# A change to a kernel

A Trainium2 kernel in raw Bass. Each change is traced through the code before it is run; then its result is given, and at the end why.

## The inputs

From the reference program:

~~~python
D_MODEL = 1024
BATCH = 1
SEQ = 128
DEPTH = 1
DEC_BATCH = 1
DEC_SEQ = 512
PAST_LEN = 256
GRID_W = 64
HG_WIDTH = D_MODEL // 2
HG_DK = 128
HG_HEADS = HG_WIDTH // HG_DK
HG_DV = HG_WIDTH // HG_HEADS
HY_WIDTH = D_MODEL - HG_WIDTH
N_IN = 5 * HG_WIDTH + 3 * HY_WIDTH
CHUNK = 64
CONV_W = 3
D_FF = 2816
HY_BANDS = 16
HY_EMB = 1 + 2 * HY_BANDS
HY_ORDER = 64
HY_TARGET = 1e-2
HY_FAST = 0.3
HY_SLOW = 1.5
EPS = 1e-6
kernel_name = "hybrid_hgrn2_hyena_diffusion_step"
F32 = jnp.float32
_drawn_inputs = setup_inputs
def setup_inputs(seed: int = 0) -> dict:
    key = jax.random.key(seed)
    ks = jax.random.split(key, 32)
    n = lambda k, s, sc: jax.random.normal(k, s, F32) * sc
    D = D_MODEL
    return {
        "x_prompt": n(ks[0], (BATCH, SEQ, D), 1.0),
        "x_sample": n(ks[1], (DEC_BATCH, DEC_SEQ, D), 1.0),
        "state_hgrn": n(ks[2], (DEC_BATCH, DEPTH, 2, HG_HEADS, HG_DK, HG_DV), 0.5),
        "c": n(ks[3], (DEC_BATCH, D), 1.0),
        "c_ctx": n(ks[4], (D,), 1.0),
        "w_in": n(ks[5], (DEPTH, D, N_IN), D ** -0.5),
        "w_out": n(ks[6], (DEPTH, D, D), D ** -0.5),
        "ada_w": n(ks[7], (DEPTH, D, 6 * D), 0.5 * D ** -0.5),
        "ada_b": n(ks[8], (DEPTH, 6 * D), 0.02),
        "norm1_w": 1.0 + n(ks[9], (DEPTH, D), 0.05),
        "norm2_w": 1.0 + n(ks[10], (DEPTH, D), 0.05),
        "hg_lb_fwd": n(ks[11], (DEPTH, HG_WIDTH), 1.0),
        "hg_lb_bwd": n(ks[12], (DEPTH, HG_WIDTH), 1.0),
        "hg_norm_w": 1.0 + n(ks[13], (DEPTH, HG_WIDTH), 0.05),
        "hy_conv_w": n(ks[14], (DEPTH, CONV_W, 3 * HY_WIDTH), 0.6),
        "hy_w1": n(ks[15], (DEPTH, HY_EMB, HY_ORDER), HY_EMB ** -0.5),
        "hy_b1": n(ks[16], (DEPTH, HY_ORDER), 0.1),
        "hy_freq1": 1.0 + n(ks[17], (DEPTH, HY_ORDER), 0.05),
        "hy_w2": n(ks[18], (DEPTH, HY_ORDER, HY_ORDER), HY_ORDER ** -0.5),
        "hy_b2": n(ks[19], (DEPTH, HY_ORDER), 0.1),
        "hy_freq2": 1.0 + n(ks[20], (DEPTH, HY_ORDER), 0.05),
        "hy_w3": n(ks[21], (DEPTH, HY_ORDER, 2 * HY_WIDTH), HY_ORDER ** -0.5),
        "hy_d": n(ks[22], (DEPTH, HY_WIDTH), 1.0),
        "hy_norm_w": 1.0 + n(ks[23], (DEPTH, HY_WIDTH), 0.05),
        "ffn_w_up": n(ks[24], (DEPTH, D, 2 * D_FF), D ** -0.5),
        "ffn_conv_w": n(ks[25], (DEPTH, CONV_W, 2 * D_FF), 0.6),
        "ffn_w_down": n(ks[26], (DEPTH, D_FF, D), D_FF ** -0.5),
        "final_norm_w": 1.0 + n(ks[27], (D,), 0.05),
    }
def setup_inputs(seed=0):
    import zlib
    import numpy as np
    out = dict(_drawn_inputs(seed))
    spreads = {}
    factors = {'state_hgrn': 8.0,
     'norm2_w': 4.025,
     'hg_norm_w': 8.0,
     'hy_b1': 8.0,
     'hy_freq1': 8.0,
     'hy_b2': 7.586,
     'hy_freq2': 8.0,
     'hy_norm_w': 5.827}
    for name, (base, spread) in spreads.items():
        noise = np.random.default_rng([zlib.crc32(name.encode()), seed]).standard_normal(out[name].shape)
        drawn = base * np.exp(spread * noise) if base else spread * noise
        out[name] = __import__('jax').numpy.asarray(drawn.astype(out[name].dtype))
    for name, factor in factors.items():
        out[name] = (out[name] * factor).astype(out[name].dtype)
    return out
~~~

## The kernel

This version passes the check below. Parts that the changes do not touch are left out, as marked.

~~~python
import math
from contextlib import ExitStack
import numpy as np
import concourse.bass as bass
from concourse import mybir
F32 = mybir.dt.float32
F32R = mybir.dt.float32r
U32 = mybir.dt.uint32
U8 = mybir.dt.uint8
ALU = mybir.AluOpType
ACT = mybir.ActivationFunctionType
P = 128
D = 1024
KD = D // P
TS, TP = 512, 128
T = TS + TP
NT = T // P
HT = T // 2
GRID = 64
ROWS = TS // GRID
PADROW = GRID + 1
PADS = ROWS * PADROW
CONV = PADS + TP
PAD = CONV + 2
HEADS = 4
HW = 512
NC = HW // P
F = 2816
NF = F // P
NHID = 64
# ... lines 31 to 34 left out
UNIT = 1024
RAW = 2
RAWS = 3
SPLITS = 3
ROUNDS = [(0, 8), (8, 8), (16, 6)]
VEC = {}
# ... lines 41 to 45 left out
    VEC[_name] = _at
    _at += _n
NVEC = _at
TILES, _hy = [], 0
# ... lines 50 to 53 left out
TILES += [("hy", _i) for _i in range(_hy, 3 * NC)]
STEPS = 12
FIRST_STEP = 9
DIAG, LEVEL0, KTURN, KV, OUT, NORM = 0, 1, 8, 9, 10, 11
def tile_column(tile):
    kind, i = tile
# ... lines 60 to 66 stand in the diff
SLOT_WOUT = SLOT_ADA2 + ADA2
SLOT_ADA3 = SLOT_WOUT + WOUT
SLOT_FFN = SLOT_ADA3 + ADA3
ADA_SLOTS = [*range(ADA1), *range(SLOT_ADA2, SLOT_WOUT), *range(SLOT_ADA3, SLOT_FFN)]
# ... lines 71 to 73 left out
    for _n in range(2):
        SLOT_UNITS += [min(4, _nf - f) // 2 for f in range(0, _nf, 4)]
NSLOT = len(SLOT_UNITS)
# ... lines 77 to 84 stand in the diff
    def token_major(pairs, name, value):
        nonlocal plain
        for _ in range(pairs - 1):
# ... lines 88 to 95 stand in the diff
    for _, nf in ROUNDS:
        out.extend(("half_made", 2 * (t + i) + 2) for i in range(2 * nf))
        t += 2 * nf
        for _ in range(2):
            down += NT
            token_major(nf // 2, "down_made", down)
# ... lines 102 to 139 left out
def ap(t, offset, dims):
    base = t[:]
    return bass.AP(tensor=base.tensor, offset=offset, ap=[base.ap[0], *[list(d) for d in dims]])
def build(nc, io):
    ctx = ExitStack()
    def sb(stack, name, shape, dt=F32):
        return stack.enter_context(nc.sbuf_tensor(name, [P, *shape], dt))
    sems = {}
    def sem(name):
        if name not in sems:
            sems[name] = ctx.enter_context(nc.semaphore(name))
        return sems[name]
    with ctx:
        raw = sb(ctx, "raw", [RAWS, RAW * UNIT])
        w_hi = sb(ctx, "w_hi", [SPLITS, UNIT], F32R)
        w_lo = sb(ctx, "w_lo", [SPLITS, UNIT], F32R)
        h_hi = sb(ctx, "h_hi", [KD, T], F32R)
        h_lo = sb(ctx, "h_lo", [KD, T], F32R)
        vec = sb(ctx, "vec", [NVEC])
        ident = sb(ctx, "ident", [P])
# ... lines 160 to 165 stand in the diff
        stat = sb(ctx, "stat", [3, 2, NT])
        knorm = sb(ctx, "knorm", [2, 2 * NC])
        mid = ExitStack()
        kspec = sb(mid, "kspec", [2, 2, 2, HW])
        kspec_p = sb(mid, "kspec_p", [2, HW])
# ... lines 171 to 184 left out
        row_e = sb(early, "row_e", [2, HW])
        part = sb(early, "part", [2, HW])
        early.close()
        o_hg = sb(mid, "o_hg", [NC, T])
        x2 = sb(mid, "x2", [NC, CONV])
# ... lines 190 to 194 left out
        KK = sb(hg, "KK", [2, T])
# ... lines 196 to 198 left out
        QQ = sb(hg, "QQ", [2, T])
# ... lines 200 to 202 left out
        ktok = sb(hg, "ktok", [2, 4, P])
# ... lines 204 to 214 left out
        U = sb(hy, "U", [2, 2, 2, HW])
# ... lines 216 to 218 left out
        sq = sb(hy, "sq", [CONV])
        row_h = sb(hy, "row_h", [2, HW])
# ... lines 221 to 227 left out
        norm2 = ExitStack()
        xn = sb(norm2, "xn", [NT, D])
        hf2 = sb(norm2, "hf2", [2, T])
        row_l = sb(norm2, "row_l", [2, HW])
# ... lines 232 to 238 left out
        ps = ctx.enter_context(nc.psum_tensor("ps", [P, 8, 512], F32))
        def v(name, i=0, n=1):
            return vec[:, VEC[name] + i:VEC[name] + i + n]
# ... lines 242 to 245 left out
            def link(ins, name=None):
                name = name or own
                count[name] = count.get(name, 0) + 1
                ins.then_inc(sem(name), 1)
                eng.wait_ge(sem(name), count[name])
# ... lines 251 to 257 left out
        units_before = [sum(SLOT_UNITS[i] for i in range(s + 1) if not IS_ADA[i]) for s in range(NSLOT)]
        NH = 2 * len(TILES)
        def half_bank(n):
# ... lines 261 to 269 stand in the diff
            return 6 if j and j % 2 else 4
        def x_rows(i):
            return io["x_sample"][0][i * P:(i + 1) * P, :] if i < TS // P else io["x_prompt"][0]
        block = ctx.enter_context(nc.Block())
        @block.sync
        def _(eng):
            def load(dst, src, name):
                eng.dma_start(dst, src).then_inc(sem(name), 16)
            def slot(s):
                if s >= RAWS:
                    o = s - RAWS
                    if IS_ADA[o]:
                        eng.wait_ge(sem("ada_used"), ada_before[o])
                    else:
                        eng.wait_ge(sem("hi_ready"), units_before[o])
                        eng.wait_ge(sem("lo_ready"), units_before[o])
                n = SLOT_UNITS[s] * UNIT
                load(raw[:, s % RAWS, 0:n], io["slots"][s, :, 0:n], f"raw_in{s % RAWS}")
            def store_state(h):
                eng.wait_ge(sem("new_states"), h + 1)
                load(io["new_state"][0, 0].rearrange("d h k w -> h k d w")[h], newst[:, :, :], "stored")
# ... lines 291 to 308 left out
            slot(ADA1)
            eng.wait_ge(sem("h_split"), KD)
            eng.wait_ge(sem("kspec_ready"), 5)
            load(ap(QQ, 0, [(P, LEVELS), (1, P)]).bitcast(U32), io["masks"], "ld_hg")
            load(eyes[:, :], io["diag"], "ld_hg")
# ... lines 314 to 321 stand in the diff
            store_state(HEADS - 1)
            eng.wait_ge(sem("head_steps"), (HEADS - 1) * STEPS + OUT + 1)
            load(itab[:, :, :, :, :], io["itab"], "ld_itab")
# ... lines 325 to 332 stand in the diff
            for s in range(SLOT_WOUT + 2, NSLOT):
                slot(s)
            for i in range(NT):
                eng.wait_ge(sem("y_ready"), i + 1)
                dst = io["y_sample"][0][i * P:(i + 1) * P, :] if i < TS // P else io["y_prompt"][0]
                load(dst, x1[:, i, :], "stored")
            eng.wait_ge(sem("stored"), 16 * (NT + HEADS))
        @block.scalar
        def _(eng):
            link = linker(eng, "act_own")
            A = nc.scalar.activation
            def split_hi(n):
                if n >= NU:
                    return
                s, u = UNITS[n]
                arrived(eng, s)
                if n >= SPLITS:
                    unit_free(eng, n - SPLITS)
                A(w_hi[:, n % SPLITS, :], raw[:, s % RAWS, u * UNIT:(u + 1) * UNIT],
                  ACT.Copy).then_inc(sem("hi_ready"), 1)
            def spread(src, pad, half, name):
                if half == 0:
                    A(pad[:, 1:1 + 5 * PADROW].rearrange("p (r c) -> p r c", c=PADROW)[:, :, 0:GRID],
                      src.rearrange("p (r c) -> p r c", c=GRID), ACT.Copy).then_inc(sem(name), 1)
# ... lines 357 to 360 left out
            def ada_row(b):
                eng.wait_ge(sem("ada_used"), 2 * b + 2)
                if b >= 2:
                    eng.wait_ge(sem("ada_cols"), b - 1)
                A(ADA_ROWS[b][0:2, b % 2, :], ps[0:2, ROW_BANK[b], :], ACT.Copy).then_inc(sem("ada_row"), 1)
# ... lines 366 to 410 left out
            eng.wait_ge(sem("gain_ready"), 1)
            def take_odd(n):
                cs = n % 2
# ... lines 414 to 416 left out
                A(part[:, cs, :], ps[:, 4 + 2 * cs + 1, :], ACT.Copy).then_inc(sem("kodd"), 1)
            for k in range(KD):
                modulate(0, k)
                if k == 4:
# ... lines 421 to 432 stand in the diff
                    if j:
                        eng.wait_ge(sem("head_steps"), h * STEPS + j)
                    A(kc[:, j % 2, :], ap(KK, 0, [(2 << j, T >> (j + 1)), (T + (1 << j), 2), (1, 1 << j)]),
                      ACT.Copy).then_inc(sem("kc_ready"), 1)
                if j == KTURN:
                    eng.wait_ge(sem("head_steps"), h * STEPS + KTURN + 1)
                    A(ktok[:, :, :, :], banks(4, 2 * 512), ACT.Copy).then_inc(sem("ktok_ready"), 1)
                if j == OUT:
                    eng.wait_ge(sem("head_steps"), h * STEPS + OUT + 1)
                    A(o_hg[:, h, :], banks(6), ACT.Square).then_inc(sem("osq_ready"), 1)
                if j == NORM:
                    eng.wait_ge(sem("head_steps"), h * STEPS + NORM + 1)
                    A(o_hg[:, h, :], banks(4), ACT.Sqrt, scale=1.0 / P, bias=eps[:, :]).then_inc(sem("rms_ready"), 1)
            for n in range(NH):
                kind, i = TILES[n // 2]
# ... lines 448 to 455 stand in the diff
                        eng.wait_ge(sem("head_steps"), (i - 1) * STEPS + DIAG + 1)
                    A(qs[:, c0:c0 + HT], src, ACT.Silu).then_inc(sem("half_free"), 1)
                elif kind == "g":
                    if i >= 2:
                        eng.wait_ge(sem("heads_done"), i - 1)
                    A(gs[:, i % 2, c0:c0 + HT], src, ACT.Silu).then_inc(sem("half_free"), 1)
                elif kind in ("ff", "fb"):
# ... lines 463 to 467 left out
                    A(KK[:, 1 - d, c0:c0 + HT], src, ACT.Sigmoid, scale=-1.0).then_inc(sem("half_free"), 1)
# ... lines 469 to 476 left out
            def take_u(i):
                eng.wait_ge(sem("u_turned"), i + 1)
                A(ut[:, i, :], ps[:, i % 4, :], ACT.Copy).then_inc(sem("ut_ready"), 1)
# ... lines 480 to 487 left out
            eng.wait_ge(sem("stored"), 16 * HEADS)
            for m in range(2):
                for cs in range(2):
# ... lines 491 to 494 left out
                    A(prod[:, cs, 0, :], ps[:, 4 * m + 2 * cs + 1, :], ACT.Copy).then_inc(sem("uodd"), 1)
            eng.wait_ge(sem("udft"), 5)
            A(Up[:, :, :], banks(0, 2 * 512), ACT.Copy).then_inc(sem("up_ready"), 1)
            for b in range(4, 8):
                ada_row(b)
            for c in range(NC):
# ... lines 501 to 506 left out
                A(ap(zc, 0, [(1, 2), (PADROW, ROWS), (2, GRID // 2)]),
                  ps[:, b, :].rearrange("p (e r c) -> p e r c", e=2, r=ROWS), ACT.Copy, scale=knorm[:, 1, c:c + 1])
                A(zc[:, PADS:CONV], ps[:, b + 1, 0:TP], ACT.Copy,
                  scale=knorm[:, 1, NC + c:NC + c + 1]).then_inc(sem("z_ready"), 1)
                eng.wait_ge(sem("yhy_ready"), c + 1)
# ... lines 512 to 531 stand in the diff
                split_hi(UNIT_WOUT + n)
            for i in range(NT):
# ... lines 534 to 541 stand in the diff
            for k in range(KD):
                modulate(1, k)
                if k in (1, 2, 3, 5):
                    gate_row((4, 5, 6, 0, 7)[k - 1])
            eng.wait_ge(sem("padf_zero"), 1)
            unit, t = UNIT_FFN, 0
            for r, (f0, nf) in enumerate(ROUNDS):
                for f in range(nf):
                    for gv in range(2):
# ... lines 551 to 558 left out
                        if gv == 0:
                            eng.wait_ge(sem("fconv"), 2 * t + 1)
                            A(cf[:, 0, :], cf[:, 0, :], ACT.Silu).then_inc(sem("silu_done"), 1)
# ... lines 562 to 579 left out
        def _(eng):
            link = linker(eng, "dve_own")
            V = nc.vector
            def split_lo(n):
                if n >= NU:
                    return
                s, u = UNITS[n]
                eng.wait_ge(sem("hi_ready"), n + 1)
                if n >= SPLITS:
                    unit_free(eng, n - SPLITS)
                V.tensor_tensor(w_lo[:, n % SPLITS, :], raw[:, s % RAWS, u * UNIT:(u + 1) * UNIT],
                                w_hi[:, n % SPLITS, :].bitcast(F32), ALU.subtract).then_inc(sem("lo_ready"), 1)
            def split_h(which, k):
                buf = (hfull, hf2)[which][:, k % 2, :]
                eng.wait_ge(sem("h_full"), KD * which + k + 1)
# ... lines 595 to 605 left out
            lb = v("lb_f", 0, 2 * NC)
            link(V.tensor_tensor(bound[:, 0, :], lb, lb, ALU.subtract), "bound_in")
            eng.wait_ge(sem("bound_exp"), 1)
            link(V.reciprocal(bound[:, 2, :], bound[:, 1, :]))
# ... lines 610 to 615 stand in the diff
            c3 = two_pi - c1 - c2
            a, q = arg[0:NHID, 0, :], arg[0:NHID, 1, :]
            for i in range(2):
# ... lines 619 to 658 left out
            eng.wait_ge(sem("ada_cols"), 4)
# ... lines 660 to 663 left out
            def join(n):
                m, cs = 1 - n // 2, n % 2
# ... lines 666 to 674 left out
            for n in range(1, 4):
                join(n)
                if n < 3:
# ... lines 678 to 685 stand in the diff
                link(V.tensor_scalar(t0, t0, bound[:, 4, fb:fb + 1], bound[:, 3, fb:fb + 1], ALU.mult, ALU.add))
                link(V.tensor_scalar(KK[:, d, :], KK[:, d, :], bound[:, 4, fb:fb + 1], None, ALU.mult),
                     "k_next" if d else None)
            def start_head(h):
                link(V.tensor_tensor(kdiag, KK[:, 0, :], KK[:, 1, :], ALU.add))
# ... lines 691 to 718 left out
            def make_states(h):
                eng.wait_ge(sem("head_steps"), h * STEPS + KV + 1)
                t7 = TT[LEVELS % 2]
                for d in range(2):
                    for n in range(3):
# ... lines 724 to 727 left out
                        col = (NT + c) if d == 0 else c
# ... lines 729 to 733 left out
            def finish_head(h):
                eng.wait_ge(sem("rms_ready"), h + 1)
# ... lines 736 to 746 left out
            eng.wait_ge(sem("v_bank"), NT)
            eng.wait_ge(sem("ld_hg"), 48)
            link(V.tensor_copy(masks[:, :, :], ap(QQ, 0, [(P, LEVELS), (1, P)]).bitcast(U32)))
            for i in range(2):
                link(V.memset(padm[:, i, :], 0.0), "pad_zero" if i else None)
            for n in range(NH):
# ... lines 753 to 760 stand in the diff
                        c, what = divmod(i, 3)
                        taps = [v("hy_conv", (w * 3 + what) * NC + c) for w in range(3)]
                        out = (cv[:, 0, :], cv[:, 1, :], x2[:, c, :])[what]
                        conv(padm[:, i % 2, :], out, taps, "hy_conv")
                        if what == 1:
                            link(V.tensor_tensor(rows64(u_hy[:, c, 0:TS]), grid(cv, 0), grid(cv, CONV), ALU.mult))
# ... lines 767 to 772 left out
                    start_head(i)
            for n in range(NH, FIRST_STEP + HEADS * STEPS):
# ... lines 775 to 781 stand in the diff
            for m in range(2):
                for cs in range(2):
                    eng.wait_ge(sem("uodd"), 2 * m + cs + 1)
                    even, odd = ps[:, 4 * m + 2 * cs, :], prod[:, cs, 0, :]
                    link(V.tensor_tensor(U[:, m, 0, cs, :], even, odd, ALU.add))
                    link(V.tensor_tensor(U[:, m, 1, 1 - cs, :], even, odd, ALU.subtract), "uspec_ready")
# ... lines 788 to 811 left out
            eng.wait_ge(sem("half_made"), NH)
            link(V.tensor_copy(h_hi[:, 0:NC, :], o_hg[:, :, :]))
            link(V.tensor_tensor(h_lo[:, 0:NC, :], o_hg[:, :, :], h_hi[:, 0:NC, :].bitcast(F32), ALU.subtract), "heads_split")
            ada_columns(4, 8, 7)
            for c in range(NC):
                eng.wait_ge(sem("z_ready"), c + 1)
                link(V.scalar_tensor_tensor(out=grid(zc, 0), in0=rows64(u_hy[:, c, 0:TS]), scalar=v("hy_d", c),
                                            in1=grid(zc, 0), op0=ALU.mult, op1=ALU.add))
# ... lines 820 to 846 stand in the diff
                xs = x1[:, i, n * HW:(n + 1) * HW]
                link(V.tensor_tensor(xs, xs, tmpd[:, :], ALU.add), name_done)
# ... lines 849 to 852 left out
            for n in range(2):
# ... lines 854 to 858 left out
                for i in range(NT):
                    eng.wait_ge(sem("mixed"), NT * n + i + 1)
# ... lines 861 to 905 left out
        def _(eng):
            mm = nc.tensor.matmul
# ... lines 908 to 911 left out
            def unit_ready(n):
                eng.wait_ge(sem("hi_ready"), n + 1)
                eng.wait_ge(sem("lo_ready"), n + 1)
                return w_hi[:, n % SPLITS, :], w_lo[:, n % SPLITS, :]
            def ada_block(b, parts=(0, 1)):
                bank = ROW_BANK[b]
                if 0 in parts and bank in ROW_BANK[:b]:
                    eng.wait_ge(sem("ada_row"), b - ROW_BANK[:b][::-1].index(bank))
                for i in parts:
                    slot = ADA_SLOTS[2 * b + i]
                    arrived(eng, slot)
                    for kk in range(4):
                        k = 4 * i + kk
                        last = mm(ps[0:2, bank, :], silu_c[:, k, :], raw[:, slot % RAWS, kk * HW:(kk + 1) * HW],
                                  start=(k == 0), stop=(k == KD - 1))
                    last.then_inc(sem("ada_used"), 1)
# ... lines 928 to 934 stand in the diff
            def ada_blocks(b0, b1):
                for b in range(b0, b1):
                    ada_block(b)
                    if b > b0:
                        ada_turn(b - 1, 7)
                ada_turn(b1 - 1, 7)
            def taps(i):
                if i >= 2:
                    eng.wait_ge(sem("taps_ready"), i - 1)
                for d in range(2):
                    last = mm(ps[:, 4 + 2 * (i % 2) + d, :], hid[0:NHID, 1, i * P:(i + 1) * P],
                              w3[0:NHID, d * HW:(d + 1) * HW], start=True, stop=True)
                last.then_inc(sem("taps_made"), 1)
            eng.wait_ge(sem("ld_filt"), 32)
            mm(ps[0:NHID, 0, :], w1[0:NEMB, :], feats[0:NEMB, 0:TS], start=True, stop=True)
            mm(ps[0:NHID, 1, 0:TP], w1[0:NEMB, :], feats[0:NEMB, TS:T], start=True, stop=True).then_inc(sem("hid_made"), 1)
            eng.wait_ge(sem("silu_c"), 1)
# ... lines 952 to 955 left out
            mm(ps[0:NHID, 1, 0:TP], w2[0:NHID, :], hid[0:NHID, 0, TS:T], start=True, stop=True).then_inc(sem("hid_made"), 1)
# ... lines 957 to 980 left out
            def turn(src, which, before, between):
                for k in range(KD):
# ... lines 983 to 988 left out
                    for i in range(NT):
                        if k == 0:
                            eng.wait_ge(sem("x_scaled"), NT * which + i + 1)
                        dst = ps[:, b, i * P:(i + 1) * P] if i < 4 else ps[:, b + 1, 0:P]
                        last = nc.tensor.transpose(dst, src[:, i, k * P:(k + 1) * P], ident[:, :])
                    last.then_inc(sem("h_turned"), 1)
                    between(k)
            def filter_dft(n, cs, e, k):
                rhs = filt[:, 0, 2 * e + k, :] if cs == 0 else decay[:, 2 * e + k, :]
                m = 1 - n // 2
                last = mm(ps[:, 4 + 2 * cs + e, :], ktab[:, cs, e, k, m * P:(m + 1) * P], rhs, start=(k == 0), stop=(k == 1))
                if e and k:
                    last.then_inc(sem("kdft"), 1)
# ... lines 1002 to 1011 left out
                    for k in range(2):
                        filter_dft(n, n % 2, e, k)
# ... lines 1014 to 1027 stand in the diff
                        last = split_product(ps[:, bank[i], :], [x[:, k, i * P:(i + 1) * P] for x in lhs],
                                             [x[:, kk * HW:(kk + 1) * HW] for x in (hi, lo)],
                                             k == 0, k == 2 * pairs - 1)
                    if p == pairs - 1:
# ... lines 1032 to 1043 stand in the diff
            def step(h, j):
                if j == DIAG:
                    eng.wait_ge(sem("qk_next"), 8 * h + 1)
                    if h:
                        eng.wait_ge(sem("rms_ready"), h)
                    for c in range(NT):
                        last = mm(chunk(j, c), kdiag[:, c * P:(c + 1) * P], qs[:, c * P:(c + 1) * P], start=True, stop=True)
                elif j < KTURN:
# ... lines 1052 to 1059 left out
                    for c in range(NT):
                        last = mm(chunk(j, c), kc[:, l % 2, c * P:(c + 1) * P],
                                  ap(QQ, c * P, [(2 * s, P // (2 * s)), (T + s, 2), (1, s)]), start=True, stop=True)
                elif j == KTURN:
                    eng.wait_ge(sem("k_next"), 8 * h + 8)
                    eng.wait_ge(sem("scores_taken"), 8 * h + 7)
                    for d in range(2):
                        for n, c in enumerate((0, 1, 2, 4) if d == 0 else (1, 2, 3, 4)):
                            last = nc.tensor.transpose(ps[:, 4 + d, n * P:(n + 1) * P], KK[:, d, c * P:(c + 1) * P], ident[:, :])
# ... lines 1069 to 1074 left out
                elif j == OUT:
                    eng.wait_ge(sem("new_states"), h + 1)
                    eng.wait_ge(sem("scores_taken"), 8 * h + 8)
                    for c in range(NT):
                        out = ps[:, 6, c * P:(c + 1) * P] if c < 4 else ps[:, 7, 0:P]
                        cols = slice(c * P, (c + 1) * P)
                        last = mm(out, vtok[:, c, h * P:(h + 1) * P], scores[:, cols], start=True, stop=(c == 4))
                        if c < 4:
# ... lines 1083 to 1085 left out
                            last = mm(out, sbk, QQ[:, 0, cols], start=False, stop=True)
                elif j == NORM:
                    eng.wait_ge(sem("osq_ready"), h + 1)
                    mm(ps[:, 4, :], ones[:, :], o_hg[:, h, 0:TS], start=True, stop=True)
                    last = mm(ps[:, 5, 0:TP], ones[:, :], o_hg[:, h, TS:T], start=True, stop=True)
                last.then_inc(sem("head_steps"), 1)
            def half_product(n, unit, half):
                bank = half_bank(n)
                hi, lo = unit_ready(unit)
                for k in range(KD):
                    if n == NH:
                        eng.wait_ge(sem("h_split"), KD + k + 1)
                    cols = slice(half * HT, (half + 1) * HT)
                    last = split_product(ps[:, bank, 0:HT], [x[:, k * P:(k + 1) * P] for x in (hi, lo)],
                                         (h_hi[:, k, cols], h_lo[:, k, cols]), k == 0, k == KD - 1)
                last.then_inc(sem("half_made"), 1)
            for n in range(NH):
                if n < 4:
                    eng.wait_ge(sem("v_ready"), V_BANKS.index(n) + 1)
                elif n == 4:
# ... lines 1106 to 1112 stand in the diff
                for c in range(NC):
                    if i < 4:
                        e, k = divmod(i, 2)
                        src = ap(u_hy, c * T + 2 * P * k + e, [(2, P)])
                    else:
                        src = u_hy[:, c, TS:T]
                    last = nc.tensor.transpose(ps[:, i % 4, c * P:(c + 1) * P], src, ident[:, :])
                last.then_inc(sem("u_turned"), 1)
            for n in range(NH, FIRST_STEP + HEADS * STEPS):
                if step_at(n)[1] == NORM:
                    eng.wait_ge(sem("half_free"), NH)
                    eng.wait_ge(sem("u_ready"), NC)
# ... lines 1125 to 1131 left out
            for m in range(2):
                if m:
                    eng.wait_ge(sem("heads_done"), HEADS)
                for cs in range(2):
                    for e in range(2):
                        for k in range(2):
                            last = mm(ps[:, 4 * m + 2 * cs + e, :], utab[:, cs, e, k, m * P:(m + 1) * P],
# ... lines 1139 to 1143 left out
            mm(ps[:, 1, :], ptab[:, 0, 1, :], ut[:, NT - 1, :], start=True, stop=True).then_inc(sem("udft"), 1)
# ... lines 1145 to 1147 left out
            def sum_channels(c):
                eng.wait_ge(sem("ysq_ready"), c + 1)
                for half in range(2):
                    last = mm(ps[:, 4 + half, 0:CONV // 2], ones[:, :], sq[:, half * (CONV // 2):(half + 1) * (CONV // 2)],
                              start=(c == 0), stop=(c == NC - 1))
                last.then_inc(sem("ysq_used"), 1)
            for c in range(NC):
                b = 2 * (c % 2)
                if c >= 2:
                    eng.wait_ge(sem("z_ready"), c - 1)
                cols = slice(c * P, (c + 1) * P)
                for e in range(2):
                    for n, (m, cs) in enumerate(((0, 0), (0, 1), (1, 0), (1, 1))):
                        lhs = U[:, m, cs, 0, cols] if e == 0 else U[:, m, 1 - cs, 1, cols]
                        mm(ps[:, b, e * 256:(e + 1) * 256], lhs, itab[:, m, cs, e, :], start=(n == 0), stop=(n == 3))
                for cs in range(2):
                    last = mm(ps[:, b + 1, 0:TP], Up[:, cs, cols], ptab[:, 1, cs, :], start=(cs == 0), stop=(cs == 1))
# ... lines 1165 to 1176 stand in the diff
                    eng.wait_ge(sem("row_ready"), r - 2)
                col = (2 + 3 * which) * KD + 4 * half + k
                last = mm(ps[:, 5 + r % 3, k * P:(k + 1) * P], ap(mod, 2 * col + s, [(0, P)]), ident[:, :],
                          start=True, stop=True)
# ... lines 1181 to 1206 stand in the diff
            turn(xn, 1, (), gate_between)
            eng.wait_ge(sem("row_ready"), 8)
            unit, n = UNIT_FFN, NH
            for r, (f0, nf) in enumerate(ROUNDS):
# ... lines 1211 to 1217 left out
                for half in range(2):
# ... lines 1219 to 1224 left out
                    token_major(unit, nf // 2, (a_hi, a_lo), "down_made", before_down,
                                tiles_first=x == 2 * len(ROUNDS) - 1)
# ... lines 1227 to 1231 left out
def lay_out(x):
    cols = np.zeros((P, NVEC), np.float32)
    def put(name, a):
        a = np.asarray(a).reshape(-1)
        n = -(-a.size // P)
        for i in range(n):
            part = a[i * P:(i + 1) * P]
# ... lines 1239 to 1244 left out
    def cut(w, r0, nr, c0, ncol):
        return w[r0:r0 + nr * P, c0:c0 + ncol].reshape(nr, P, ncol).transpose(1, 0, 2).reshape(P, nr * ncol)
    ada, w_in, w_out = x["ada_w"][0], x["w_in"][0], x["w_out"][0]
# ... lines 1248 to 1250 left out
    def slot(*parts):
        nonlocal s
        at = 0
        for p in parts:
# ... lines 1255 to 1276 stand in the diff
        for n in range(2):
            for f in range(f0, f0 + nf, 4):
                slot(cut(down, f * P, min(4, f0 + nf - f), n * HW, HW))
    return cols, slots
OUTS = [("y_prompt", (1, TP, D)), ("y_sample", (1, TS, D)), ("new_state", (1, 1, 2, HEADS, P, P))]
def kernel(**inputs):
# ... lines 1283 to 1290 left out
    for name, a in given.items():
        arrays[f"in_{name}"] = np.ascontiguousarray(a)
        io[name] = nc.dram_tensor(f"in_{name}", a.shape, mybir.dt.from_np(a.dtype), kind="ExternalInput").ap()
    for name, shape in OUTS:
        io[name] = nc.dram_tensor(f"out_{name}", shape, F32, kind="ExternalOutput").ap()
# ... lines 1296 to 1298 left out
~~~

## The check

Each version is built for the chip and then run in the instruction-level simulator with its race detector on. The run must end, and the outputs must be finite and agree with the reference within bounds. A version can fail by a data race, a semaphore race, a deadlock, NaN or inf, wrong values, a read of memory that it has not written, or a refusal by the build. The simulator fills memory that was never written with NaN and refuses most reads of bytes that still belong to an earlier tile.

## Change 1, to the kernel above

~~~diff
--- before.py
+++ after.py
@@ -60,7 +60,10 @@
     if kind == "hy":
         return 5 * HW + (i % 3) * HW + (i // 3) * P
     return {"q": 0, "ff": 1, "fb": 2, "g": 4}[kind] * HW + i * P
-ADA1, IV, PROJ, ADA2, WOUT, ADA3 = 8, 2, len(TILES) // 2, 12, 4, 4
+FINE = (8, 9)
+ADA_BLOCKS = (0, 1, 2, 3, 4, 5, 6, 7, 10, 11)
+MIXED = 4 * len(FINE)
+ADA1, IV, PROJ, ADA2, WOUT, ADA3 = 8, 4, MIXED - 4 + (len(TILES) - MIXED + 4) // 2, 8, 4, 4
 SLOT_IV = ADA1
 SLOT_PROJ = SLOT_IV + IV
 SLOT_ADA2 = SLOT_PROJ + PROJ
@@ -77,8 +80,9 @@
 IS_ADA = [s in ADA_SLOTS for s in range(NSLOT)]
 UNITS = [(s, u) for s in range(NSLOT) if not IS_ADA[s] for u in range(SLOT_UNITS[s])]
 NU = len(UNITS)
-UNIT_TILE = 2 * IV
-UNIT_WOUT = UNIT_TILE + len(TILES)
+def tile_unit(t):
+    return 2 * (IV + t) if t < MIXED - IV else MIXED + IV + t
+UNIT_WOUT = MIXED + IV + len(TILES)
 UNIT_FFN = UNIT_WOUT + 2 * WOUT
 def unit_last():
     out, plain, down = [], 0, 0
@@ -88,8 +92,10 @@
             plain += 1
             out.append(("unit_done", plain))
         out.append((name, value))
-    token_major(2 * IV, "v_bank", NT)
+    token_major(IV, "v_bank", NT)
     out.extend(("half_made", 2 * t + 2) for t in range(len(TILES)))
+    for j in range(MIXED):
+        out.insert(2 * j + 1, ("fine_used", j + 1))
     token_major(WOUT, "mixed", NT)
     token_major(WOUT, "mixed", 2 * NT)
     t = len(TILES)
@@ -160,6 +166,7 @@
         ones = sb(ctx, "ones", [P])
         eps = sb(ctx, "eps", [1])
         silu_c = sb(ctx, "silu_c", [KD, 2])
+        silu_parts = sb(ctx, "silu_parts", [KD, 4], F32R)
         mod = sb(ctx, "mod", [6 * KD, 2])
         gain = sb(ctx, "gain", [2, KD, 2])
         bound = sb(ctx, "bound", [5, 2 * NC])
@@ -261,9 +268,18 @@
             return n % 4 if n < NH else 5 + (n - NH) % 3
         def step_at(n):
             return divmod(n - FIRST_STEP, STEPS) if FIRST_STEP <= n < FIRST_STEP + HEADS * STEPS else None
-        ADA_ROWS = [row_e] * 4 + [row_h] * 6 + [row_l] * 2
-        ROW_BANK = (2, 2, 0, 1, 6, 5, 6, 5, 6, 6, 6, 5)
+        ADA_ROWS = [row_e] * 4 + [row_h] * 4 + [row_l] * 2
+        ROW_BANK = (2, 2, 0, 1, 6, 5, 6, 5, 6, 5)
         V_BANKS = (2, 3, 0, 1, 4)
+        def fine_rows(f):
+            return ap(ktok, f * HW, [(1, HW)])[0:4]
+        def ahead(n):
+            t = n // 2
+            if t < MIXED - IV:
+                return (tile_unit(t) + 1, tile_unit(t) + 2)
+            if t == MIXED - IV:
+                return (tile_unit(t) + 1, tile_unit(t) + 2)
+            return (tile_unit(t) + 2,) if t < len(TILES) - 2 else ()
         def sizes(i):
             return ap((part, arg)[i % 2], 0, [(HW, 2), (1, HW)])
         def score_bank(j):
@@ -314,8 +330,9 @@
             load(state0[:, :, :, :], io["state_hgrn"][0, 0].rearrange("d h k w -> k d h w"), "ld_hg")
             for s in range(ADA1 + 1, SLOT_ADA2 + 2):
                 slot(s)
-                if s - SLOT_PROJ in (8, 11, 14):
-                    store_state((s - SLOT_PROJ - 8) // 3)
+                if s - SLOT_PROJ in (10, 13):
+                    store_state((s - SLOT_PROJ - 10) // 3)
+            store_state(2)
             eng.wait_ge(sem("head_steps"), (HEADS - 1) * STEPS + KTURN + 1)
             eng.wait_ge(sem("scores_taken"), HEADS * 8)
             load(utab[:, :, :, :, :], io["utab"], "ld_utab")
@@ -325,8 +342,8 @@
             load(ptab[:, :, :, :], io["ptab"][:, 1:3], "ld_itab")
             for s in range(SLOT_ADA2 + 2, SLOT_WOUT + 2):
                 slot(s)
-            eng.wait_ge(sem("merged"), 1)
-            eng.wait_ge(sem("ada_cols"), 10)
+            eng.wait_ge(sem("merged"), 2)
+            eng.wait_ge(sem("ada_cols"), 8)
             for i in range(NT):
                 load(x1[:, i, :], x_rows(i), "ld_res")
             load(fnw[:, :], io["final_norm_w"].partition_broadcast(P), "ld_fnw")
@@ -421,12 +438,16 @@
                     take_odd(0)
             for n in range(1, 4):
                 take_odd(n)
-            for n in range(2 * IV):
-                split_hi(n + 2)
+            for n in range(2, 2 * IV + 1):
+                split_hi(n)
             eng.wait_ge(sem("kspec_ready"), 5)
             for i in range(NT):
                 eng.wait_ge(sem("v_bank"), i + 1)
                 A(vtok[:, i, :], ps[:, V_BANKS[i], :], ACT.Copy).then_inc(sem("v_ready"), 1)
+            def fine_row(f):
+                eng.wait_ge(sem("fine_used"), 4 * f + 4)
+                A(fine_rows(f), ps[0:4, 6 + f, :], ACT.Copy).then_inc(sem("fine_row"), 1)
+            fine_row(0)
             def step(h, j):
                 if j < KTURN - 1:
                     eng.wait_ge(sem("k_next"), 8 * h + j + 1)
@@ -448,8 +469,11 @@
                 half = n % 2
                 c0 = half * HT
                 src = ps[:, half_bank(n), 0:HT]
-                if half == 0 and n < NH - 4:
-                    split_hi(UNIT_TILE + n // 2 + 2)
+                if half == 0:
+                    for unit in ahead(n):
+                        split_hi(unit)
+                if n == 2 * (MIXED - IV):
+                    fine_row(1)
                 eng.wait_ge(sem("half_made"), n + 1)
                 if kind == "q":
                     if i:
@@ -512,20 +536,18 @@
                 if c:
                     eng.wait_ge(sem("ysq_used"), c)
                 A(sq[:, :], x2[:, c, :], ACT.Square).then_inc(sem("ysq_ready"), 1)
-            ada_row(8)
+                if c < 2:
+                    split_hi(UNIT_WOUT + c)
             eng.wait_ge(sem("ysq_used"), NC)
             A(ap(sq, 0, [(CONV // 2, 2), (1, CONV // 2)]), ap(ps, 4 * 512, [(512, 2), (1, CONV // 2)]), ACT.Sqrt,
               scale=1.0 / HW, bias=eps[:, :]).then_inc(sem("rms_ready"), 1)
-            split_hi(UNIT_WOUT)
-            split_hi(UNIT_WOUT + 1)
-            ada_row(9)
             def gate_row(r):
                 eng.wait_ge(sem("row_made"), r + 1)
                 A(grow[:, r // 4, (r // 2) % 2, (r % 2) * 512:(r % 2 + 1) * 512], ps[:, 5 + r % 3, :],
                   ACT.Copy).then_inc(sem("row_ready"), 1)
             split_hi(UNIT_WOUT + 2)
             split_hi(UNIT_WOUT + 3)
-            eng.wait_ge(sem("merged"), 1)
+            eng.wait_ge(sem("merged"), 2)
             for r in range(4):
                 gate_row(r)
             for n in range(4, 2 * WOUT):
@@ -534,8 +556,8 @@
                 eng.wait_ge(sem("x1_ready"), NT + i + 1)
                 row_norm(1, i, x1, hf2)
                 if i == 2:
-                    ada_row(10)
-            ada_row(11)
+                    ada_row(8)
+            ada_row(9)
             split_hi(UNIT_FFN)
             split_hi(UNIT_FFN + 1)
             eng.wait_ge(sem("gain_ready"), 2)
@@ -610,6 +632,9 @@
             link(V.tensor_tensor(bound[:, 2, :], bound[:, 1, :], bound[:, 2, :], ALU.mult))
             link(V.tensor_tensor(bound[:, 3, :], bound[:, 2, :], bound[:, 2, :], ALU.subtract))
             link(V.tensor_scalar(bound[:, 4, :], bound[:, 3, :], -1.0, 1.0, ALU.mult, ALU.add))
+            eng.wait_ge(sem("silu_c"), 1)
+            link(V.tensor_copy(silu_parts[:, :, 0:2], silu_c[:, :, :]))
+            link(V.tensor_tensor(silu_parts[:, :, 2:4], silu_c[:, :, :], silu_parts[:, :, 0:2].bitcast(F32), ALU.subtract))
             two_pi = 2.0 * math.pi
             c1 = 6.28125
             c2 = float(np.float32(two_pi - c1))
@@ -678,8 +703,8 @@
                     split_lo(n - 1)
             eng.wait_ge(sem("kdft"), 5)
             link(V.tensor_copy(kspec_p[:, :, :], ps[:, 0:2, :]), "kspec_ready")
-            for n in range(2 * IV):
-                split_lo(n + 2)
+            for n in range(2, 2 * IV + 1):
+                split_lo(n)
             def bound_gates(h, d):
                 t0 = TT[0][:, (1 - d) * T:(2 - d) * T]
                 fb = NC * d + h
@@ -753,8 +778,18 @@
                 kind, i = TILES[n // 2]
                 if step_at(n):
                     pass_k(*step_at(n))
-                if n % 2 == 0 and n < NH - 4:
-                    split_lo(UNIT_TILE + n // 2 + 2)
+                if n % 2 == 0:
+                    for unit in ahead(n):
+                        split_lo(unit)
+                if n == 2 * (MIXED - IV) + 1:
+                    eng.wait_ge(sem("fine_cols"), 2)
+                    scale2 = mod[:, 4 * FINE[0]:4 * FINE[0] + 4 * len(FINE), :]
+                    link(V.tensor_tensor(scale2, ap(ps, 5 * 512, [(4, 4 * len(FINE)), (1, 2)]),
+                                         ap(vec, VEC["ada_b"] + 4 * FINE[0], [(1, 4 * len(FINE)), (0, 2)]), ALU.add))
+                    link(V.tensor_tensor(scale2, ap(ps, 5 * 512 + 2, [(4, 4 * len(FINE)), (1, 2)]), scale2, ALU.add))
+                    link(V.scalar_tensor_tensor(out=gain[:, 1, :, :], in0=scale2, scalar=1.0,
+                                                in1=ap(vec, VEC["norm2"], [(1, KD), (0, 2)]),
+                                                op0=ALU.add, op1=ALU.mult), "gain_ready")
                 if n % 2:
                     eng.wait_ge(sem("half_free"), n + 1)
                     if kind == "hy":
@@ -775,7 +810,7 @@
                 pass_k(*step_at(n))
                 step(*step_at(n))
             def ada_columns(b0, b1, bank):
-                eng.wait_ge(sem("ada_cols"), b1)
+                eng.wait_ge(sem("ada_cols"), ADA_BLOCKS.index(b1 - 1) + 1)
                 link(V.tensor_tensor(mod[:, 4 * b0:4 * b1, :], ap(ps, bank * 512 + 8 * b0, [(2, 4 * (b1 - b0)), (1, 2)]),
                                      ap(vec, VEC["ada_b"] + 4 * b0, [(1, 4 * (b1 - b0)), (0, 2)]), ALU.add), "mod_ready")
             eng.wait_ge(sem("stored"), 16 * HEADS)
@@ -820,27 +855,25 @@
                 link(V.scalar_tensor_tensor(out=zc[:, PADS:CONV], in0=u_hy[:, c, TS:T], scalar=v("hy_d", c),
                                             in1=zc[:, PADS:CONV], op0=ALU.mult, op1=ALU.add))
                 link(V.tensor_tensor(x2[:, c, :], x2[:, c, :], zc[:, :], ALU.mult), "yhy_ready")
+                if c in (1, 2):
+                    split_lo(UNIT_WOUT + c - 1)
             eng.wait_ge(sem("rms_ready"), HEADS + 1)
             link(V.reciprocal(sq[:, :], sq[:, :]))
-            for c in range(NC):
-                link(V.scalar_tensor_tensor(out=x2[:, c, :], in0=x2[:, c, :], scalar=v("hy_norm", c),
-                                            in1=sq[:, :], op0=ALU.mult, op1=ALU.mult))
-            split_lo(UNIT_WOUT)
-            split_lo(UNIT_WOUT + 1)
-            for lo in range(2):
-                for dst, src in ((ap((h_hi, h_lo)[lo], NC * T, [(T, NC), (GRID, ROWS), (1, GRID)]),
-                                  ap(x2, 0, [(CONV, NC), (PADROW, ROWS), (1, GRID)])),
-                                 (ap((h_hi, h_lo)[lo], NC * T + TS, [(T, NC), (1, TP)]),
-                                  ap(x2, PADS, [(CONV, NC), (1, TP)]))):
-                    last = "merged" if lo and len(src.shape) == 3 else None
-                    if not lo:
-                        link(V.tensor_copy(dst, src))
-                    else:
-                        hi = bass.AP(tensor=h_hi[:].tensor, offset=dst.offset, ap=dst.ap).bitcast(F32)
-                        link(V.tensor_tensor(dst, src, hi, ALU.subtract), last)
-            ada_columns(8, 10, 7)
-            link(V.scalar_tensor_tensor(out=gain[:, 1, :, :], in0=mod[:, 4 * KD:5 * KD, :], scalar=1.0,
-                                        in1=ap(vec, VEC["norm2"], [(1, KD), (0, 2)]), op0=ALU.add, op1=ALU.mult), "gain_ready")
+            for pair in range(2):
+                cs = (2 * pair, 2 * pair + 1)
+                for c in cs:
+                    link(V.scalar_tensor_tensor(out=x2[:, c, :], in0=x2[:, c, :], scalar=v("hy_norm", c),
+                                                in1=sq[:, :], op0=ALU.mult, op1=ALU.mult))
+                at, src_at = (NC + cs[0]) * T, cs[0] * CONV
+                latent = [(T, 2), (GRID, ROWS), (1, GRID)]
+                context = [(T, 2), (1, TP)]
+                x_lat = ap(x2, src_at, [(CONV, 2), (PADROW, ROWS), (1, GRID)])
+                x_ctx = ap(x2, src_at + PADS, [(CONV, 2), (1, TP)])
+                link(V.tensor_copy(ap(h_hi, at, latent), x_lat))
+                link(V.tensor_copy(ap(h_hi, at + TS, context), x_ctx))
+                link(V.tensor_tensor(ap(h_lo, at, latent), x_lat, ap(h_hi, at, latent).bitcast(F32), ALU.subtract))
+                link(V.tensor_tensor(ap(h_lo, at + TS, context), x_ctx, ap(h_hi, at + TS, context).bitcast(F32),
+                                     ALU.subtract), "merged")
             def add(which, i, n, name_taken, name_done):
                 s = int(i == NT - 1)
                 link(V.tensor_tensor(tmpd[:, :], ps[:, i, :], grow[:, which, s, n * HW:(n + 1) * HW], ALU.mult), name_taken)
@@ -928,7 +961,7 @@
             def ada_turn(b, bank):
                 eng.wait_ge(sem("ada_row"), b + 1)
                 for k in range(4):
-                    col = 8 * b + 2 * k
+                    col = 8 * ADA_BLOCKS[b] + 2 * k
                     last = nc.tensor.transpose(ps[:, bank, col:col + 2], ADA_ROWS[b][0:2, b % 2, k * P:(k + 1) * P],
                                                ident[0:2, 0:2])
                 last.then_inc(sem("ada_cols"), 1)
@@ -1014,14 +1047,29 @@
             eng.wait_ge(sem("h_full"), KD)
             mm(ps[:, 0, :], ptab_k[:, 0, :], filt[:, 0, NT - 1, :], start=True, stop=True)
             mm(ps[:, 1, :], ptab_k[:, 1, :], decay[:, NT - 1, :], start=True, stop=True).then_inc(sem("kdft"), 1)
-            def token_major(unit0, pairs, lhs, name, before, bank=range(NT), part=None, tiles_first=False):
+            def fine_unit(j):
+                hi, lo = unit_ready(2 * j + 1)
+                for kk in range(2):
+                    k = 2 * (j % 4) + kk
+                    for n, w in enumerate((hi, lo)):
+                        last = mm(ps[0:4, 6 + j // 4, :], silu_parts[:, k, :], w[:, kk * HW:(kk + 1) * HW],
+                                  start=(k == 0 and n == 0), stop=(k == KD - 1 and n == 1))
+                last.then_inc(sem("fine_used"), 1)
+            def fine_turn(f):
+                eng.wait_ge(sem("fine_row"), f + 1)
+                for k in range(4):
+                    col = 16 * f + 4 * k
+                    last = nc.tensor.transpose(ps[:, 5, col:col + 4], fine_rows(f)[:, k * P:(k + 1) * P], ident[0:4, 0:4])
+                last.then_inc(sem("fine_cols"), 1)
+            def token_major(unit0, pairs, lhs, name, before, bank=range(NT), part=None, tiles_first=False, mixed=False):
                 steps = [(p, i) for p in part or range(pairs) for i in range(NT)]
                 if tiles_first:
                     steps.sort(key=lambda step: (step[1] // 2, step[1] < 2 and step[0] == pairs - 1, step[1]))
                 for p, i in steps:
+                    unit = unit0 + (2 if mixed else 1) * p
                     if i == 0:
-                        unit_ready(unit0 + p)
-                    hi, lo = (w[:, (unit0 + p) % SPLITS, :] for w in (w_hi, w_lo))
+                        unit_ready(unit)
+                    hi, lo = (w[:, unit % SPLITS, :] for w in (w_hi, w_lo))
                     for kk in range(2):
                         k = 2 * p + kk
                         before(p, i, k)
@@ -1032,12 +1080,14 @@
                         last.then_inc(sem(name), 1)
                     elif i == NT - 1:
                         last.then_inc(sem("unit_done"), 1)
+                    if mixed and i == NT - 1:
+                        fine_unit(p)
             def before_v(p, i, k):
                 if i == 0:
                     eng.wait_ge(sem("h_split"), k + 1)
                 if p == 0 and i == 2 and k == 0:
                     eng.wait_ge(sem("kspec_ready"), 5)
-            token_major(0, 2 * IV, (h_hi, h_lo), "v_bank", before_v, V_BANKS)
+            token_major(0, IV, (h_hi, h_lo), "v_bank", before_v, V_BANKS, mixed=True)
             def chunk(j, c):
                 b = score_bank(j)
                 return ps[:, b, c * P:(c + 1) * P] if c < 4 else ps[:, b + 1, 0:P]
@@ -1106,7 +1156,15 @@
                     eng.wait_ge(sem("v_ready"), NT)
                 if n >= 4:
                     eng.wait_ge(sem("half_free"), n - 3)
-                half_product(n, UNIT_TILE + n // 2, n % 2)
+                half_product(n, tile_unit(n // 2), n % 2)
+                if n % 2 and n // 2 < MIXED - IV:
+                    fine_unit(IV + n // 2)
+                if n == 1:
+                    fine_turn(0)
+                if n == 2 * (MIXED - IV):
+                    fine_turn(1)
+                if n == 2 * (MIXED - IV) + 1:
+                    eng.wait_ge(sem("gain_ready"), 2)
                 if step_at(n):
                     step(*step_at(n))
             def turn_u(i):
@@ -1165,12 +1223,6 @@
                 last.then_inc(sem("z_made"), 1)
                 if c:
                     sum_channels(c - 1)
-            eng.wait_ge(sem("mod_ready"), 1)
-            ada_block(8)
-            sum_channels(NC - 1)
-            ada_block(9)
-            ada_turn(8, 7)
-            ada_turn(9, 7)
             def gate_part(r, k):
                 which, s, half = r // 4, (r // 2) % 2, r % 2
                 if r >= 3 and k == 0:
@@ -1181,26 +1233,30 @@
                 if k == 3:
                     last.then_inc(sem("row_made"), 1)
             def before_mixed(p, i, k):
-                pass
+                if p == 0 and i == 2 and k == 0:
+                    sum_channels(NC - 1)
+                if p == 0 and i == NT - 1 and k == 0:
+                    eng.wait_ge(sem("rms_ready"), HEADS + 1)
             def before_mixed2(p, i, k):
                 if k == 0:
                     eng.wait_ge(sem("mixed_taken"), i + 1)
             eng.wait_ge(sem("heads_split"), 1)
-            eng.wait_ge(sem("rms_ready"), HEADS + 1)
+            eng.wait_ge(sem("z_ready"), NC)
             token_major(UNIT_WOUT, WOUT, (h_hi, h_lo), "mixed", before_mixed, part=range(2))
             eng.wait_ge(sem("merged"), 1)
             token_major(UNIT_WOUT, WOUT, (h_hi, h_lo), "mixed", before_mixed, part=range(2, 3))
-            eng.wait_ge(sem("mod_ready"), 2)
+            eng.wait_ge(sem("mod_ready"), 1)
             for r in range(4):
                 for k in range(4):
                     gate_part(r, k)
+            eng.wait_ge(sem("merged"), 2)
             token_major(UNIT_WOUT, WOUT, (h_hi, h_lo), "mixed", before_mixed, part=range(3, 4))
             token_major(UNIT_WOUT + WOUT, WOUT, (h_hi, h_lo), "mixed", before_mixed2)
             eng.wait_ge(sem("row_ready"), 4)
-            ada_blocks(10, 12)
+            ada_blocks(8, 10)
             def gate_between(k):
                 if k == 0:
-                    eng.wait_ge(sem("mod_ready"), 3)
+                    eng.wait_ge(sem("mod_ready"), 2)
                 for part in range(3 * k, min(3 * k + 3, 16)):
                     gate_part(4 + part // 4, part % 4)
             eng.wait_ge(sem("mixed_taken"), 2 * NT)
@@ -1255,22 +1311,23 @@
             slots[s, :, at:at + p.shape[1]] = p
             at += p.shape[1]
         s += 1
-    def ada_block(b):
-        for i in range(2):
-            slot(cut(ada, i * HW, 4, b * HW, HW))
-    for b in range(ADA1 // 2):
-        ada_block(b)
-    for i in range(IV):
-        slot(cut(w_in, i * HW, 4, 3 * HW, HW))
-    for i in range(0, len(TILES), 2):
-        slot(*[cut(w_in, 0, KD, tile_column(t), P) for t in TILES[i:i + 2]])
-    for b in range(ADA1 // 2, (ADA1 + ADA2) // 2):
-        ada_block(b)
+    def ada_blocks(b0, b1):
+        for b in ADA_BLOCKS[b0:b1]:
+            for i in range(2):
+                slot(cut(ada, i * HW, 4, b * HW, HW))
+    def tile(t):
+        return cut(w_in, 0, KD, tile_column(TILES[t]), P)
+    ada_blocks(0, 4)
+    for j in range(MIXED):
+        slot(cut(w_in, 2 * j * P, 2, 3 * HW, HW) if j < IV else tile(j - IV),
+             cut(ada, 2 * (j % 4) * P, 2, FINE[j // 4] * HW, HW))
+    for t in range(MIXED - IV, len(TILES), 2):
+        slot(tile(t), tile(t + 1))
+    ada_blocks(4, 8)
     for n in range(2):
         for i in range(2):
             slot(cut(w_out, i * HW, 4, n * HW, HW))
-    for b in range((ADA1 + ADA2) // 2, (ADA1 + ADA2 + ADA3) // 2):
-        ada_block(b)
+    ada_blocks(8, 10)
     for f0, nf in ROUNDS:
         for f in range(f0, f0 + nf):
             slot(cut(up, 0, KD, f * P, P), cut(up, 0, KD, F + f * P, P))
~~~

### Trace

**Step 1, the hunks.**
- Constants: `IV` 4, `MIXED` 8, `PROJ`, `ADA2` 8, ten `ADA_BLOCKS`, `tile_unit`, `UNIT_WOUT`.
- `unit_last`: `fine_used` entries are interleaved.
- New SBUF buffer `silu_parts` (128 bytes a partition), F32R.
- `ROW_BANK` and `ADA_ROWS` get ten entries; `fine_rows` borrows `ktok`; `ahead` names the units to split.
- Sync: state stores move; `merged` 2 and `ada_cols` 8 guard the x1 load.
- Scalar: units 2..8 are split first; `fine_row` reads banks 6 and 7; WOUT splits move into the z loop; `ada_row` is renumbered.
- Vector: `silu_parts`, splits, gain from bank 5 at n=9, merging in two pairs.
- Tensor: `fine_unit`, `fine_turn`, mixed `token_major`, blocks 8 and 9 gone, `sum_channels(NC - 1)` and several waits moved.
- `lay_out`: new slot order.

**Step 2, do slots and units agree?** There are 16 + 12 = 28 tiles. PROJ = 4 + 24/2 = 16, so `SLOT_PROJ` = 12 and `SLOT_ADA2` = 28. IV + PROJ = 20 slots make 40 units, and `UNIT_WOUT` = 8+4+28 = 40. `tile_unit`: tile 0 is 8, tile 3 is 14, tile 4 is 16, tile 27 is 39. ADA slots are 8+8+4 = 20, ten blocks. `lay_out` writes eight mixed slots, twelve tile pairs, blocks 4..7, w_out, then blocks 10 and 11. The fine half holds rows `2 * (j % 4) * P`, which match `k = 2 * (j % 4) + kk`. They agree.

**Step 3, does `unit_last` name the right last reader?** The list starts as v0..v3, h0, h1 and so on. Insertions at 1,3,..,15 give v0,f0,..,v3,f3,h0,f4,..,h3,f7,h4. Unit 6 is `v_bank` 5, unit 7 is `fine_used` 4, unit 14 is `half_made` 8 and unit 16 is `half_made` 10. The tensor code uses `unit0 + 2p` and `2 * j + 1`, the same units.

**Step 4, is every unit split once, without a cycle?** Units 2..8 come first. `ahead` gives 9,10 at t=0; 11,12 at t=1; 15,16 at t=3; 17,18 at t=4; 19 at t=5; 39 at t=25; then nothing. Unit 12 waits for unit 9, `fine_used` 5, issued after half 1, while ACT stands at n=2. Unit 16 waits for `fine_used` 7, after half 5, at ACT n=6. Unit 18 waits for `fine_used` 8, after half 7, at ACT n=8. Each is posted before the tensor queue needs the new unit.

**Step 5, banks 6 and 7 while the fine product accumulates.** The filter DFT used banks 4..7. `before_v` waits for `kspec_ready` 5 at p=0, i=2, before `fine_unit(0)`, so joins and odd copies are finished. V uses banks 2,3,0,1,4 and halves use 0..3. Bank 6 sees j=0..3 with one start, bank 7 sees j=4..7. The first score step is after half 9. No other start clears these partial sums.

**Step 6, the turn through bank 5.** `fine_turn(0)` follows half 1 and waits for `fine_row` 1; ACT posts that after `fine_used` 4, before its half loop. `fine_turn(1)` follows half 8, and ACT's `fine_row(1)` at n=8 needs only `fine_used` 8. DVE at n=9 waits for `fine_cols` 2. Columns 16f+4k match the stride 4 of the two reads, with the low parts at +2. A later transpose clears bits, not data, as the Trainium skill's PSUM page says. DIAG writes banks 4 and 5 only after `gain_ready` 2.

**Step 7, can the `gain_ready` wait close a cycle?** DVE runs `pass_k(0, 0)` first. Its body is left out. ACT's kc copy for j=0 needs only `k_next` 1, with no `head_steps`, so the printed producer does not depend on the held tensor step. Whether `pass_k` itself waits on `head_steps` is not printed; nothing shown makes a cycle.

**Step 8, who orders `ktok` and `silu_parts`?** ACT writes `ktok` rows after `v_bank` NT and `kspec_ready` 5, so early-stack users are past. Its next write is after KTURN, which follows both turns on the tensor queue. `silu_parts` is written by linked DVE operations after `silu_c`. `unit_ready(1)` waits for `lo_ready` 2; the first `split_lo` calls are in omitted code, but the printed order puts the filter joins with their splits behind this point. The ACT position of `silu_c` is also left out. Both stationary [P,4] and moving operands are F32R. Four output rows carry hi and lo, and DVE adds both, one PSUM input per instruction, as the PSUM page demands.

**Step 9, stores.** Store 0 follows the load of slot offset 10, whose buffer is freed by tile 11's split near n=18. Head 1 needs newst near n=30. Store 1 follows offset 13, freed by tile 17 near n=30, ahead of n=42. Store 2 follows ADA2+1, freed by tile 25's split at n=46, ahead of n=54. Even if `make_states` waits on `stored`, progress holds.

**Step 10, the WOUT phase.** ACT splits 40 at c=0 and 41 at c=1; DVE follows at c=1 and c=2. Slot WOUT reuses the raw buffer of an ADA2 slot, consumed by blocks 4..7. The mixed product starts after `z_ready` NC, so banks 0..3 are free. `sum_channels(3)` runs at i=2; bank 4 is written at i=4 only after `rms_ready` 5. ACT posts that before splitting 42 and 43, so no cycle arises. Unit 43 waits for unit 40, finished once `rms_ready` passes.

**Step 11, is the pairwise merge read too soon?** Parts 0 and 1 read k=0..3, covered by `heads_split`. Part 2 reads k=4,5, covered by `merged` 1 (c=0,1). Part 3 reads k=6,7 after `merged` 2. Offsets `(NC + cs[0]) * T` and `cs[0] * CONV` match the old strides. Splits of 42 and 43 on DVE are left out; after the pairs they would still serve part 2.

**Step 12, gates and last ada blocks.** Gate row 0 uses bank 5, read by ACT before `rms_ready`; row 2 uses bank 7 after `mod_ready` 1. DVE posts 1 for blocks 4..7, and blocks 10, 11 make it 2, as `gate_between` now expects. `ADA_BLOCKS.index(11) + 1` = 10 and turn columns start at 80. ACT's `modulate(1)` has an early `gain_ready` 2, but `merged` 2 follows DVE's `ada_columns(4, 8, 7)`, so shift columns are ordered. x1's load at `ada_cols` 8 covers the last `row_h` reader, block 7.

**Step 13, forecast.** No printed line leads to a fault. The riskiest access is the DIAG write of bank 5 beside the gain read, closed by `eng.wait_ge(sem("gain_ready"), 2)`. What remains is the unseen place of `silu_c` on ACT and the body of `pass_k`. A pass is expected.

Verdict before the run: it passes the check (chance of passing: 82 in 100).

### Result

The version passed the check.

## Why change 1 passed

A near version deadlocked:

~~~text
DeadlockException: Deadlock detected!
simulate(): machine quiescent with 13 timeline(s) still parked — deadlock:
  Core 0: ACT waits for DVE, DVE waits for ACT.
  Core 0: ACT is stuck at I-897 (EventSemaphore, just before kernel.py:538): yhy_ready (Sem172) is 2 and must be >= 3. DVE I-2601 (TensorTensor, kernel.py:857) would add 1, but comes 4 instructions after I-2594, where DVE is stuck; 1 more instruction would add to it.
  Core 0: DVE is stuck at I-2594 (EventSemaphore, just before kernel.py:612): hi_ready (Sem118) is 40 and must be >= 41. ACT I-908 (Activation, kernel.py:368) would add 1, but comes 8 instructions after I-897, where ACT is stuck; 73 more instructions would add to it.
[cut]
~~~

From that version to this one:

~~~diff
--- before.py
+++ after.py
@@ -537,6 +537,6 @@
                     eng.wait_ge(sem("ysq_used"), c)
                 A(sq[:, :], x2[:, c, :], ACT.Square).then_inc(sem("ysq_ready"), 1)
-            split_hi(UNIT_WOUT)
-            split_hi(UNIT_WOUT + 1)
+                if c < 2:
+                    split_hi(UNIT_WOUT + c)
             eng.wait_ge(sem("ysq_used"), NC)
             A(ap(sq, 0, [(CONV // 2, 2), (1, CONV // 2)]), ap(ps, 4 * 512, [(512, 2), (1, CONV // 2)]), ACT.Sqrt,
~~~

The change is most exposed in the z loop, where ACT and DVE each wait for the other. At `c`, ACT waits for `yhy_ready` at c + 1. DVE posts that from its product and then, for c of 1 or 2, calls `split_lo(UNIT_WOUT + c - 1)`, which waits for `hi_ready` at 41, then 42.

The near version made both `split_hi` calls after ACT's loop. DVE finished c = 1, leaving `yhy_ready` at 2, and stopped with "hi_ready (Sem118) is 40 and must be >= 41". ACT stood at c = 2 needing `yhy_ready` 3, with its split still ahead of it. The message names both waits.

Here `if c < 2:` with `split_hi(UNIT_WOUT + c)` stands inside the loop. ACT issues unit 40 at c = 0 and unit 41 at c = 1. ACT's wait for 2 at c = 1 is met by a DVE product that precedes `split_lo(40)`. DVE's wait for 42 at c = 2 needs only ACT's c = 1 trip. Every increment therefore comes before the wait that needs it.

The rule comes from the code and the message: a wait blocks its engine's stream, so the matching increment must not stand behind a wait that depends on it.

On a chip. No chip run of this version is shown, and a pass in the simulator leaves that open.

The trace in hindsight. The forecast was right. One statement is false: step 8 says that the first `split_lo` calls are in omitted code, but the context of the Vector hunk prints `split_lo(n - 1)` under `if n < 3:`, which gives units 0 and 1 after `join(1)` and `join(2)`. Its conclusion about the order stands. Step 10 decided the place: "ACT splits 40 at c=0 and 41 at c=1; DVE follows at c=1 and c=2". Those trips are right, but its no-cycle argument covers only `rms_ready` and units 42 and 43. The `yhy_ready` against `hi_ready` cycle was never tested, and step 13 ranked the bank 5 gain read as the riskiest place instead.

Step 7 left the body of `pass_k` open, step 8 the position of `silu_c` on ACT, and step 11 the DVE splits of 42 and 43. The pass settles these doubts for this simulated run only.

To carry over. When a split handed from one engine to another is moved into a loop in which the two already wait on each other, walk both streams trip by trip and check that each increment precedes any wait that depends on its consumer.
